# A change to a kernel

A Trainium2 kernel in raw Bass. Each change is traced through the code before it is run; then its result is given, and at the end why.

## The inputs

From the reference program:

~~~python
D_MODEL = 1024
BATCH = 1
SEQ = 512
DEPTH = 2
CHUNK = 64
Q_BLOCK = 128
EPS = 1e-6
D_PLE = 256
D_FF = 2816
A_HEADS = 8
A_KV_HEADS = 2
A_HEAD_DIM = 64
A_WINDOW = 128
A_WINDOW_CHUNKS = A_WINDOW // CHUNK
S5_CH = 256
S5_GROUP = 16
S5_GROUPS = S5_CH // S5_GROUP
S5_STATE = 64
C_HEADS = 8
C_HEAD_DIM = 64
C_Q_RANK = 256
C_KV_RANK = 128
IDX_HEADS = 4
IDX_DIM = 64
TOPK_MAX = 256
D_HEADS = 4
D_HEAD_DIM = 64
EV_WIDTHS = (A_HEADS * A_HEAD_DIM, A_KV_HEADS * A_HEAD_DIM, A_KV_HEADS * A_HEAD_DIM, S5_CH)
EV_IN = A_HEADS * A_HEAD_DIM + 2 * A_KV_HEADS * A_HEAD_DIM + S5_CH
EV_OUT = A_HEADS * A_HEAD_DIM + S5_CH
OD_WIDTHS = (C_Q_RANK, C_KV_RANK, IDX_DIM, IDX_HEADS,
             2 * D_HEADS * D_HEAD_DIM, 2 * D_HEADS * D_HEAD_DIM, 2 * D_HEADS * D_HEAD_DIM)
OD_IN = C_Q_RANK + C_KV_RANK + IDX_DIM + IDX_HEADS + 6 * D_HEADS * D_HEAD_DIM
OD_OUT = C_HEADS * C_HEAD_DIM + 2 * D_HEADS * D_HEAD_DIM
kernel_name = 'hybrid_streaming_encoder'
~~~

The reference program's inputs, by name, type and shape:

~~~text
x: float32 [1, 512, 1024]
p: float32 [2, 1, 512, 256]
norms: float32 [2, 4, 1024]
ffn_w_gate: float32 [2, 2, 1024, 2816]
ffn_w_up: float32 [2, 2, 1024, 2816]
ffn_w_down: float32 [2, 2, 2816, 1024]
ple_w_gate: float32 [2, 1024, 1024]
ple_w_proj: float32 [2, 256, 1024]
ev_w_in: float32 [1, 1024, 1024]
ev_w_out: float32 [1, 768, 1024]
a_sinks: float32 [1, 8]
s5_lam_re: float32 [1, 16, 64]
s5_lam_im: float32 [1, 16, 64]
s5_log_dt: float32 [1, 16]
s5_b_re: float32 [1, 16, 64, 16]
s5_b_im: float32 [1, 16, 64, 16]
s5_c_re: float32 [1, 16, 16, 64]
s5_c_im: float32 [1, 16, 16, 64]
s5_d: float32 [1, 16, 16]
s5_w_glu: float32 [1, 256, 256]
od_w_in: float32 [1, 1024, 1988]
od_w_out: float32 [1, 1024, 1024]
c_q_norm: float32 [1, 256]
c_kv_norm: float32 [1, 128]
c_w_uq: float32 [1, 256, 512]
c_w_uk: float32 [1, 128, 8, 64]
c_w_uv: float32 [1, 128, 8, 64]
c_w_qidx: float32 [1, 256, 256]
d_lam_q1: float32 [1, 64]
d_lam_k1: float32 [1, 64]
d_lam_q2: float32 [1, 64]
d_lam_k2: float32 [1, 64]
d_head_norm: float32 [1, 128]
final_norm: float32 [1024]
~~~

## The kernel

This version passes the check below. Parts that the changes do not touch are left out, as marked.

~~~python
from contextlib import ExitStack
import math
import concourse.bass as bass
from concourse import mybir
F32 = mybir.dt.float32
F32R = mybir.dt.float32r
I32 = mybir.dt.int32
ACT = mybir.ActivationFunctionType
ALU = mybir.AluOpType
AX_X = mybir.AxisListType.X
MULT, ADD, SUB = ALU.mult, ALU.add, ALU.subtract
P = 128
D = 1024
T = 512
FF = 2816
KD = D // P
NF = FF // P
BLOCKS = 8
SLOTS = 4
AHEAD = 2
EPS = 1e-6
GROUP = 4
QB = 128
NQ = T // QB
CH = 64
HD = 64
SCALE = HD ** -0.5
HEADS = 8
MASKED = -1e30
LOWEST = -3e38
# ... lines 31 to 33 left out
NORMS = 9
S5_G, S5_P, S5_N = 16, 16, 64
S5_J = S5_G // 2
S5_L = 8
# ... lines 38 to 43 stand in the diff
           FFN_UP + FFN_DOWN, OD_IN, OD_OUT, FFN_UP + FFN_DOWN, len(PLE_ORDER))
STARTS = tuple(sum(LENGTHS[:i]) for i in range(len(LENGTHS) + 1))
CHUNKS = STARTS[-1]
# ... lines 47 to 49 left out
IDX = 4
# ... lines 51 to 64 left out
SELECTS = {4: 1, 6: 1, 7: 5, 8: 5, 9: 4, 10: 4, 11: 4, 12: 3, 13: 4, 14: 1}
GROUP_SELECTS = {12: 2, 13: 2, 14: 2, 15: 2, 16: 2, 17: 2, 18: 1, 19: 1, 20: 1, 21: 1, 22: 1, 23: 1, 24: 1,
                 25: 1, 26: 1, 27: 1}
STEPS = ROUNDS + 2
# ... lines 69 to 89 left out
def encoder(nc, A, out):
    with ExitStack() as ctx:
        def sb(name, shape, dt=F32):
            where = nc.sbuf_base
            return ctx.enter_context(nc.sbuf_tensor(name, shape, dt)), where
        def sem(name):
            return ctx.enter_context(nc.semaphore(name))
        h, _ = sb("h", [P, KD, T])
        x_hi, at_x = sb("x_hi", [P, KD, T], F32R)
# ... lines 99 to 113 stand in the diff
        gains, _ = sb("gains", [P, NORMS, KD])
        eps, _ = sb("eps", [P, 1])
        s5_par, _ = sb("s5_par", [P, 3, S5_J])
        sc, _ = sb("sc", [P, 40, S5_J])
        stat, _ = sb("stat", [P, 8, 16])
        job, at_job = sb("job", [P, 4, 64])
        params, _ = sb("params", [P, 16])
        tile_bytes = T * 4
        def over(name, shape, where, dt=F32):
            return nc.alloc_sbuf_tensor_at(name, shape, dt, offset=where)
# ... lines 124 to 195 left out
        lam_prod = over("lam_prod", [P, 2, HD], at_lo + 4 * tile_bytes)
        o_d = over("o_d", [P, 4, T], at_hi + 4 * tile_bytes)
        unused = over("unused", [P, 4, T], at_lo + 4 * tile_bytes)
        q_t = over("q_t", [P, 4, T], at_x)
        k_t = over("k_t", [P, 4, T], at_x + 8192)
# ... lines 201 to 206 stand in the diff
        result = over("result", [P, KD, T], free_lo)
        first_sq = over("first_sq", [P, KD, T], free_lo)
        ps = ctx.enter_context(nc.psum_tensor("ps", [P, 8, T], F32))
        scratch_u = nc.dram_tensor("scratch_u", [S5_G * S5_P, S5_L, S5_C], F32).ap()
        scratch_y = nc.dram_tensor("scratch_y", [S5_G * S5_P, S5_L, S5_C], F32).ap()
        raw_loaded = [sem(f"raw_loaded{i}") for i in range(SLOTS)]
        hi_ready = sem("hi_ready")
        split_ready = sem("split_ready")
        chunk_used = sem("chunk_used")
# ... lines 216 to 223 left out
        sum_step = sem("sum_step")
# ... lines 225 to 227 left out
        rstd_ready = sem("rstd_ready")
# ... lines 229 to 236 left out
        x_free = sem("x_free")
        stored = sem("stored")
# ... lines 239 to 247 stand in the diff
        tab_taps = sem("tab_taps")
        tab_zero = sem("tab_zero")
# ... lines 250 to 271 left out
        def slot_of(first, j):
            return (first + j) % SLOTS
        def turn_of(first, j, i=0):
            return i + (first + j) // SLOTS
        def split_hi(act, first, j, i=0):
            if isinstance(i, int) and first + 4 * i + j >= CHUNKS:
                return
            slot = slot_of(first, j)
            act.wait_ge(raw_loaded[slot], turn_of(first, j, i) * 16 + 16)
            if not isinstance(i, int) or first + 4 * i + j >= SLOTS:
                act.wait_ge(chunk_used, i * 4 + (first + j - SLOTS + 1))
            act.activation(w_hi[:, slot], raw[:, slot], ACT.Copy).then_inc(hi_ready, 1)
        def split_lo(dve, first, j, i=0):
            if isinstance(i, int) and first + 4 * i + j >= CHUNKS:
                return
            slot = slot_of(first, j)
# ... lines 288 to 293 stand in the diff
            return KD * (n - 1) + k + 1
        AFTER = 8
# ... lines 296 to 298 left out
        def gained_lo(dve, n, k):
# ... lines 300 to 302 left out
            dve.scalar_tensor_tensor(out=x_lo[:, k], in0=h[:, k], scalar=gains[:, n, k:k + 1],
                                     in1=x_hi[:, k].bitcast(F32), op0=MULT, op1=SUB)\
               .then_inc(x_lo_ready, 1)
        def reciprocal_root(dve, n):
            dve.wait_ge(std_ready, n + 1)
# ... lines 308 to 314 stand in the diff
            def up(i, b):
# ... lines 316 to 326 stand in the diff
            def two_tiles(i, peeled=False):
                split_lo(dve, first, AHEAD, i)
                split_lo(dve, first, AHEAD + 1, i)
                if peeled and n == 0:
                    split_lo(dve, first, AHEAD + 2, i)
                if peeled:
                    reciprocal_root(dve, n)
                gate(i, 0)
                if not peeled or n:
                    split_lo(dve, first, AHEAD + 2, i)
                up(i, 0)
                split_lo(dve, first, AHEAD + 3, i)
                gate(i, 1)
# ... lines 340 to 349 stand in the diff
                    dve.wait_ge(tile_done, 3 * (2 * q + group) + d + 1)
                else:
                    dve.wait_ge(chunk_used, first + steps * (group + 1))
                dve.scalar_tensor_tensor(out=h[:, k], in0=ps[:, (4, 0)[group] + d], scalar=scale,
                                         in1=h[:, k], op0=MULT, op1=ADD).then_inc(h_ready, 1)
# ... lines 355 to 369 stand in the diff
                split_lo(dve, first, AHEAD + steps + j)
                if j < GROUP:
                    update(j)
                    if j:
                        low(j - 1)
                elif j - GROUP < len(beside):
                    beside[j - GROUP](dve)
                if after and j == AFTER:
                    after(dve)
            for k in range(min(steps, GROUP), KD):
                update(k)
                low(k - 1)
            low(KD - 1)
        def embedding_lo(dve, layer):
            dve.wait_ge(p_hi_ready, layer + 1)
            dve.tensor_tensor(p_lo[:], p_raw[:], p_hi[:].bitcast(F32), SUB).then_inc(p_ready, 1)
        def ple_dve(dve, layer, n, first, last=False):
            def finish_halves(k):
                for half in range(2):
                    cols = slice(half * T // 2, (half + 1) * T // 2)
                    dve.wait_ge(ple_gate, KD * layer + k + 1 + half)
                    dve.tensor_tensor(t2[:, k % 2, cols], ps[:, 4 + k % GROUP, cols],
                                      t1[:, k % 2, cols], MULT).then_inc(ple_term, 1)
                    dve.wait_ge(ple_term, KD * layer + k + 1 + half)
# ... lines 394 to 401 left out
            for j, what in enumerate(PLE_ORDER):
                if what != "G1":
                    split_lo(dve, first, AHEAD + j)
                if what[0] == "G":
# ... lines 406 to 415 left out
                    if last and k == KD - 1:
                        for half in range(2):
                            cols = slice(half * T // 2, (half + 1) * T // 2)
# ... lines 419 to 527 left out
        LAM = 30
# ... lines 529 to 672 left out
        S5_EARLY = {0: s5_angles_dve, 2: s5_zero_order_dve, 3: s5_inputs_dve, 4: s5_powers_dve,
                    5: lambda dve: (s5_rotor_start_dve(dve), s5_rotor_dve(dve, 1)),
                    6: lambda dve: s5_rotor_dve(dve, 2), 7: lambda dve: s5_rotor_dve(dve, 4),
                    8: lambda dve: s5_rotor_dve(dve, 8), 9: lambda dve: s5_rotor_dve(dve, 16),
                    10: lambda dve: s5_rotor_dve(dve, 32)}
        S5_BESIDE = (lambda dve: s5_table_dve(dve, 0), lambda dve: s5_table_dve(dve, 1), lambda dve: s5_outputs_dve(dve, 0),
                     lambda dve: s5_outputs_dve(dve, 1))
# ... lines 680 to 701 left out
                dve.tensor_tensor(glu[:, t], glu[:, t], y_act[:, t], MULT).then_inc(s5["prod_done"], 1)
# ... lines 703 to 711 left out
        def od_dve(dve):
# ... lines 713 to 879 left out
            for j in range(OD_IN):
# ... lines 881 to 897 left out
                left = SELECTS.get(j, 0)
# ... lines 899 to 926 left out
            dve.wait_ge(split_ready, first + OD_IN + 4)
# ... lines 928 to 944 left out
        def _(dve):
            dve.wait_ge(gains_loaded, 16)
            for k in range(KD):
                gained_lo(dve, 0, k)
                if k == 0:
                    split_lo(dve, 0, 0)
# ... lines 951 to 968 stand in the diff
            dve.wait_ge(end["rstd"], 1)
            blocks = [P, NQ, QB]
            dve.tensor_tensor(t1[:, 0].rearrange("p (m q) -> p m q", m=NQ),
                              ident[:].unsqueeze(1).to_broadcast(blocks),
# ... lines 973 to 979 left out
        def _(sp):
            sp.dma_start(gains[:], A["gains"]).then_inc(gains_loaded, 16)
            for slot in range(SLOTS):
                sp.dma_start(raw[:, slot], A["weights"][slot]).then_inc(raw_loaded[slot], 16)
# ... lines 984 to 988 left out
            def load(place):
                sp.wait_ge(split_ready, place - SLOTS + 1)
# ... lines 991 to 1029 left out
            after = -(-STARTS[8] // SLOTS)
# ... lines 1031 to 1035 left out
            rows = out.rearrange("(k p) t -> p k t", p=P)
# ... lines 1037 to 1040 left out
            sp.dma_start(rows[:, 0:POOL_OUT], result[:, 0:POOL_OUT]).then_inc(stored, 16)
            sp.wait_ge(stored, 16 * KD // 2)
        def sum_squares(pool, n, between=None):
            done = sums_before(n)
            if n == 0:
                for k in range(1, KD):
                    pool.wait_ge(first_squared, k + 1)
                    if k > 1:
                        pool.wait_ge(sum_step, k - 1)
                    pool.tensor_tensor(sumsq[:], first_sq[:, 0] if k == 1 else sumsq[:],
                                       first_sq[:, k], ADD).then_inc(sum_step, 1)
                return
            for k in range(KD - 1 if n == NORMS - 1 else KD):
# ... lines 1054 to 1056 left out
                if k == 0:
                    pool.wait_ge(ssq_ready, n)
                    pool.tensor_tensor(sumsq[:], h[:, 0], h[:, 0], MULT).then_inc(sum_step, 1)
                    done += 1
                    continue
                pool.tensor_tensor(square[:, k % 2], h[:, k], h[:, k], MULT).then_inc(sum_step, 1)
                pool.wait_ge(sum_step, done + 1)
# ... lines 1064 to 1069 stand in the diff
                              (c0_im, "s5_c_im")):
                pool.dma_start(dst[:], A[name]).then_inc(tab_in, 16)
        def placed_zero(pool):
            pool.wait_ge(chunk_used, STARTS[0] + FFN_UP + NF // 2 + 6)
            pool.memset(placed[:], 0.0).then_inc(tab_zero, 1)
        def ev_pool(pool):
# ... lines 1076 to 1079 left out
            for m in range(NQ):
                if m == 2:
                    pool.wait_ge(chunk_used, STARTS[2])
                    pool.dma_start(w_glu[:], A["w_glu"]).then_inc(glu_loaded, 16)
                pool.wait_ge(ev["recip"], m + 1)
                pool.tensor_tensor(prob[m % 2][:], prob[m % 2][:],
                                   stat[:, 4 + m % 2, 0:HEADS].unsqueeze(2)
                                   .to_broadcast([P, HEADS, P]), MULT).then_inc(ev["normed"], 1)
        def load_embedding(pool, layer, segment):
            pool.wait_ge(chunk_used, STARTS[segment + 1] - NF // 2 + 3)
            pool.dma_start(p_raw[:], A["pT"][layer].rearrange("(k p) t -> p k t", p=P))\
                .then_inc(p_loaded, 16)
        def od_pool(pool):
# ... lines 1093 to 1115 left out
            def d_scale(i):
                pool.wait_ge(od_s["d_rstd"], 1)
                blocks = o_d[:, i].rearrange("p (m d) -> p m d", m=NQ)
                pool.tensor_tensor(blocks, blocks, stat[:, 5, NQ * i:NQ * i + NQ].unsqueeze(2)
                                   .to_broadcast([P, NQ, P]), MULT).then_inc(od_s["d_scaled"], 1)
# ... lines 1121 to 1129 left out
        def _(pool):
# ... lines 1131 to 1133 left out
            pool.memset(ident[:], 0.0).then_inc(const_ready, 1)
            pool.wait_ge(const_ready, 4)
            pool.affine_select(out=ident[:], in_=ident[:], compare_op=ALU.not_equal, fill=1.0,
# ... lines 1137 to 1153 stand in the diff
            for k in range(POOL_OUT):
                pool.tensor_scalar(result[:, k], h[:, k], gains[:, 8, k:k + 1], None, MULT)\
                    .then_inc(end["gained"], 1)
            pool.wait_ge(end["copied"], 1)
            pool.wait_ge(end["gained"], POOL_OUT)
# ... lines 1159 to 1161 left out
        def root(act, n):
            act.wait_ge(ssq_ready, n + 1)
            act.activation(std[:], ps[:, 3 if n in (3, 7) else 4], ACT.Sqrt, bias=eps[:, 0:1],
                           scale=1.0 / D).then_inc(std_ready, 1)
        def gained_hi(act, n, k):
            if n == 0:
                act.wait_ge(h_loaded[k // 2], 16)
            else:
                act.wait_ge(h_ready, tiles_before(n, k))
# ... lines 1171 to 1182 stand in the diff
                if split or not peeled:
                    split_hi(act, first, AHEAD, i)
                    split_hi(act, first, AHEAD + 1, i)
# ... lines 1186 to 1191 stand in the diff
                    split_hi(act, first, AHEAD + 2, i)
                product_hi(i * 2, 0)
# ... lines 1194 to 1212 stand in the diff
                split_hi(act, first, AHEAD + steps + j)
                if j < GROUP and n < NORMS - 1:
                    gained_hi(act, n, j)
                if after and j == at:
                    after(act)
            if then:
                then(act)
            if n < NORMS - 1:
                for k in range(min(steps, GROUP), KD):
                    gained_hi(act, n, k)
        def embedding_hi(act, layer):
            act.wait_ge(p_loaded, 16 * (layer + 1))
            act.activation(p_hi[:], p_raw[:], ACT.Copy).then_inc(p_hi_ready, 1)
        def ple_act(act, layer, n, first, last=False):
            for j, what in enumerate(PLE_ORDER):
                if what != "G1":
                    split_hi(act, first, AHEAD + j)
                if what[0] == "G":
# ... lines 1231 to 1238 left out
                    if last and k == KD - 1:
                        for half in range(2):
                            cols = slice(half * T // 2, (half + 1) * T // 2)
# ... lines 1242 to 1250 left out
        def s5_turned_act(act):
            for half in range(4):
                act.wait_ge(tab_pe, half + 1)
                dst = (w_re, w_im)[half // 2]
                act.activation(dst[:, 4 * (half % 2):4 * (half % 2) + 4],
                               ps[:, 4 + half].rearrange("p (j q) -> p j q", j=4), ACT.Copy)\
                   .then_inc(tab_act, 1)
        def s5_taps_act(act):
            act.wait_ge(tab_pe, 5)
            act.activation(taps[:], ps[0:S5_P, 4:8].rearrange("p b (g x) -> p (b g) x", g=4),
                           ACT.Copy).then_inc(tab_taps, 1)
# ... lines 1262 to 1317 left out
            def gate(t):
                act.wait_ge(s5["glu_done"], t + 1)
                if t == 0:
                    act.wait_ge(y_moved, 32)
                act.activation(glu[:, t], ps[:, t], ACT.Sigmoid).then_inc(s5["gate_ready"], 1)
# ... lines 1323 to 1459 left out
        def _(act):
# ... lines 1461 to 1471 left out
            for k in range(KD):
                act.activation(first_sq[:, k], h[:, k], ACT.Square).then_inc(first_squared, 1)
                if k in (0, 3, 7):
                    split_hi(act, STARTS[0], 1 + k // 3)
            act.wait_ge(const_ready, 5)
            ffn_up_act(act, 0, 0, STARTS[0], split=False)
            def angles(act):
# ... lines 1479 to 1496 stand in the diff
                cols = slice(half * T // 2, (half + 1) * T // 2)
                act.wait_ge(h_ready, tiles_before(8, KD - 1) + half)
                act.activation(std[:, cols], h[:, KD - 1, cols], ACT.Square)\
                   .then_inc(end["square"], 1)
            act.wait_ge(end["sums"], 1)
            act.activation(stat[:, 4, 0:NQ], ps[:, 0, 0:NQ], ACT.Sqrt, bias=eps[:, 0:1],
                           scale=1.0 / D).then_inc(end["std"], 1)
            act.wait_ge(end["spread"], 2)
            act.activation(rstd[:], ps[:, 2], ACT.Copy).then_inc(end["copied"], 1)
        def in_chunk(pe, first, j, bank, i=0, n=None, rhs=(x_hi, x_lo), between=None, freed=None,
                     rows=range(KD)):
            slot = slot_of(first, j)
            if n == 0:
                pe.wait_ge(hi_ready, 1)
            else:
                pe.wait_ge(split_ready, i * 4 + (first + j + 1))
            if n:
                pe.wait_ge(h_ready, tiles_before(n, GROUP))
            for k in rows:
                if between:
                    between(k)
                if n is not None:
                    pe.wait_ge(x_lo_ready, KD * n + k + 1)
                for part, (w, x) in enumerate(((w_hi, rhs[0]), (w_hi, rhs[1]), (w_lo, rhs[0]))):
                    if n == 0 and k == 0 and part == 2:
                        pe.wait_ge(split_ready, 1)
                    last = pe.matmul(ps[:, bank], w[:, slot, k], x[:, k],
                                     start=(k == 0 and part == 0), stop=(k == KD - 1 and part == 2))
                if freed and k < KD - 1:
                    last.then_inc(freed, 1)
            if rows[-1] == KD - 1:
                last.then_inc(chunk_used, 1)
        def down_chunk(pe, first, j, group, start, stop_, rhs_hi, rhs_lo, i=0, whole=True,
                       inside={}):
            slot = slot_of(first, j)
            pe.wait_ge(split_ready, i * 4 + (first + j + 1))
# ... lines 1533 to 1543 left out
            last.then_inc(chunk_used, 1)
        def squares(pe, n):
            pe.wait_ge(sum_step, sums_before(n + 1))
# ... lines 1547 to 1567 stand in the diff
                def rhs(a, m):
                    return lambda row: a[:, bass.ds((m * 2 + row) * T, T)]
                def static(a, m):
# ... lines 1571 to 1582 left out
                if steps > 8:
                    with pe.Fori(0, 2, 1) as i:
                        for j in range(4):
                            at = i * 4 + (1 + j)
# ... lines 1587 to 1594 left out
                    chunk(m)
                    m += 1
        def ffn_pe(pe, f, n, first, between={}):
# ... lines 1598 to 1604 stand in the diff
                k = int(what[1])
                if what[0] == "P":
                    if k == 0:
# ... lines 1608 to 1611 left out
                    slot = slot_of(first, j)
                    pe.wait_ge(split_ready, first + j + 1)
# ... lines 1614 to 1620 left out
                    last.then_inc(chunk_used, 1)
# ... lines 1622 to 1626 left out
                in_chunk(pe, first, j, k % GROUP, n=n if k == 0 else None,
                         freed=x_free if k == KD - 1 and n + 1 < NORMS - 1 else None)
# ... lines 1629 to 1649 left out
        def s5_taps_pe(pe):
            pe.wait_ge(tab, TAB["outputs"])
            pe.wait_ge(tab_act, 5)
            for j in range(S5_J):
                for whole in (False, True):
                    for part, (b, c0, c) in enumerate(((bb_re, c0_re, c_re), (bb_im, c0_im, c_im))):
                        for half in range(2):
                            rows = slice(S5_N * half, S5_N * half + S5_N)
# ... lines 1658 to 1938 left out
                out_tile(place, 4, d, od_part_bank(t), od_s["part"])
# ... lines 1940 to 2036 left out
        gate, up = (_out_tiles(np, g[n][i, j]) for n in ("ffn_w_gate", "ffn_w_up"))
# ... lines 2038 to 2040 left out
        gate = _out_tiles(np, g["ple_w_gate"][i])
# ... lines 2042 to 2065 left out
    gains = np.concatenate([g["norms"].reshape(8, D), g["final_norm"][None]], 0)
# ... lines 2067 to 2094 left out
~~~

## The check

Each version is built for the chip and then run in the instruction-level simulator with its race detector on. The run must end, and the outputs must be finite and agree with the reference within bounds. A version can fail by a data race, a semaphore race, a deadlock, NaN or inf, wrong values, a read of memory that it has not written, or a refusal by the build. The simulator fills memory that was never written with NaN and refuses most reads of bytes that still belong to an earlier tile.

## Change 1, to the kernel above

~~~diff
--- before.py
+++ after.py
@@ -38,6 +38,10 @@
 S5_C = T // S5_L
 S5_T = 2
 FFN_UP, FFN_DOWN = 2 * NF, NF
+PLAIN = 4
+FAST = NF - PLAIN
+HALF = T // 2
+KH = KD // 2
 EV_IN, EV_OUT, OD_IN, OD_OUT = 8, 6, 16, 8
 PLE_ORDER = ("P0", "G0", "G1", "G2", "G3", "G4", "P1", "G5", "G6", "G7")
 LENGTHS = (FFN_UP + FFN_DOWN, EV_IN, EV_OUT, FFN_UP + FFN_DOWN, len(PLE_ORDER),
@@ -99,15 +103,15 @@
         x_lo, at_x_lo = sb("x_lo", [P, KD, T], F32R)
         act_hi, at_hi = sb("act_hi", [P, NF * T], F32R)
         act_lo, at_lo = sb("act_lo", [P, NF * T], F32R)
-        raw, _ = sb("raw", [P, SLOTS, BLOCKS, P])
-        w_hi, _ = sb("w_hi", [P, SLOTS, BLOCKS, P], F32R)
-        w_lo, _ = sb("w_lo", [P, SLOTS, BLOCKS, P], F32R)
+        raw, at_raw = sb("raw", [P, SLOTS, BLOCKS, P])
+        w_hi, at_w_hi = sb("w_hi", [P, SLOTS, BLOCKS, P], F32R)
+        w_lo, at_w_lo = sb("w_lo", [P, SLOTS, BLOCKS, P], F32R)
         t1, at_t1 = sb("t1", [P, 2, T])
         t2, at_t2 = sb("t2", [P, 2, T])
         square, at_square = sb("square", [P, 2, T])
-        rstd, _ = sb("rstd", [P, T])
         std, at_std = sb("std", [P, T])
         sumsq, at_sumsq = sb("sumsq", [P, T])
+        rstd, _ = sb("rstd", [P, T])
         ident, _ = sb("ident", [P, P])
         ones, _ = sb("ones", [P, P])
         minus, _ = sb("minus", [P, 1])
@@ -201,6 +205,16 @@
         v_h = over("v_h", [P, 4, T], at_x_lo)
         sm = [over(f"sm{i}", [P, T], a) for i, a in enumerate(
             (at_t1, at_t1 + 2048, at_t2, at_t2 + 2048, at_square, at_square + 2048))]
+        raw_half = over("raw_half", [P, 2 * SLOTS, T], at_raw)
+        wf_hi = over("wf_hi", [P, 2 * SLOTS, T], at_w_hi, F32R)
+        wf_lo = over("wf_lo", [P, 2 * SLOTS, T], at_w_lo, F32R)
+        w_sum = over("w_sum", [P, 4, T], at_square)
+        act_f = over("act_f", [P, NF * T], at_lo)
+        xn = over("xn", [P, KD, T], at_lo + 6 * tile_bytes)
+        x_sum = over("x_sum", [P, 4, KH, HALF], at_lo + 14 * tile_bytes)
+        xs_hi = over("xs_hi", [P, 4, KH, HALF], at_hi + 6 * tile_bytes, F32R)
+        xs_lo = over("xs_lo", [P, 4, KH, HALF], at_hi + 14 * tile_bytes, F32R)
+        part_sum = over("part_sum", [P, 4, T], at_x)
         p_raw = over("p_raw", [P, PLE_K, T], at_hi)
         p_hi = over("p_hi", [P, PLE_K, T], at_hi + 2 * tile_bytes, F32R)
         p_lo = over("p_lo", [P, PLE_K, T], at_hi + 4 * tile_bytes, F32R)
@@ -239,9 +253,11 @@
         out_ready = sem("out_ready")
         end = {n: sem(f"end_{n}") for n in ("square", "sums", "std", "rstd", "diag", "spread",
                                             "copied", "gained", "out")}
-        ffn_sems = [{n: sem(f"ffn{i}_{n}") for n in (
+        ffn_sems = {n: sem(f"ffn_{n}") for n in (
             "gate_scaled", "silu_done", "up_scaled", "prod_done", "act_hi_ready", "act_ready")}
-            for i in range(4)]
+        fast = {n: sem(f"fast_{n}") for n in (
+            "x_gained", "x_normed", "x_sums", "x_passed", "x_hi", "x_ready", "w_sums", "t_hi",
+            "t_ready", "product", "copied")}
         tab = sem("tab")
         tab_act = sem("tab_act")
         tab_pe = sem("tab_pe")
@@ -288,6 +304,21 @@
             dve.wait_ge(hi_ready, i * 4 + (first + j + 1))
             dve.tensor_tensor(w_lo[:, slot], raw[:, slot], w_hi[:, slot].bitcast(F32), SUB)\
                .then_inc(split_ready, 1)
+        def counted(each, f, i, b, n):
+            return i * (2 * each) + (each * (b - PLAIN + FAST * f) + n)
+        def halves_of(first, b):
+            turn = 2 * (first % SLOTS)
+            t2 = (turn + 4) % (2 * SLOTS)
+            t4 = t2 + 1 + b % 2
+            return {"own": slice(turn, turn + 2), "B11": turn, "B21": turn + 1,
+                    "T13": slice((turn + 2), (turn + 4)), "T1": turn + 2, "T3": turn + 3,
+                    "T24": slice(t2, t4 + 1, t4 - t2), "T2": t2, "T4": t4,
+                    "B22": (turn + 7) % (2 * SLOTS)}
+        def banks_of(b):
+            return ((5, 6, 7), (0, 1, 2))[b % 2]
+        def quarter(a, o):
+            rows = slice(0, KH) if o == 4 else slice(KH, KD)
+            return a[:, rows, slice(HALF, T) if o == 6 else slice(0, HALF)]
         def z_base(n):
             return 0 if n == 1 else EV_IN
         def tiles_before(n, k):
@@ -308,7 +339,7 @@
             dve.reciprocal(rstd[:], std[:]).then_inc(rstd_ready, 1)
             dve.wait_ge(rstd_ready, n + 1)
         def ffn_up_dve(dve, f, n, first):
-            s = ffn_sems[f]
+            s = ffn_sems
             def gate(i, b):
                 dve.wait_ge(chunk_used, i * 4 + (first + 2 * b + 1))
                 dve.tensor_tensor(t1[:, b], ps[:, 2 * b], rstd[:], MULT).then_inc(s["gate_scaled"], 1)
@@ -316,11 +347,11 @@
                 dve.wait_ge(chunk_used, i * 4 + (first + 2 * b + 2))
                 dve.tensor_tensor(t2[:, b], ps[:, 2 * b + 1], rstd[:], MULT)\
                    .then_inc(s["up_scaled"], 1)
-                dve.wait_ge(s["up_scaled"], i * 2 + (b + 1))
-                dve.wait_ge(s["silu_done"], i * 2 + (b + 1))
+                dve.wait_ge(s["up_scaled"], i * 2 + (b + 1) + NF * f)
+                dve.wait_ge(s["silu_done"], i * 2 + (b + 1) + NF * f)
                 dve.tensor_tensor(t2[:, b], t2[:, b], t1[:, b], MULT).then_inc(s["prod_done"], 1)
             def low(i, b):
-                dve.wait_ge(s["act_hi_ready"], i * 2 + (b + 1))
+                dve.wait_ge(s["act_hi_ready"], i * 2 + (b + 1) + NF * f)
                 span = bass.ds((i * 2 + b) * T, T)
                 dve.tensor_tensor(act_lo[:, span], t2[:, b], act_hi[:, span].bitcast(F32), SUB)\
                    .then_inc(s["act_ready"], 1)
@@ -340,10 +371,124 @@
                 low(i, 0)
                 up(i, 1)
                 low(i, 1)
+            def weight_sums(i, b):
+                slot = slot_of(first, 2 * b)
+                own = raw_half[:, 2 * slot:2 * slot + 4]
+                for k in range(2):
+                    dve.wait_ge(raw_loaded[slot + k], turn_of(first, 2 * b + k, i) * 16 + 16)
+                dve.tensor_tensor(w_sum[:, 0:2], own[:, 0:4:3],
+                                  own[:, 2].unsqueeze(1).to_broadcast([P, 2, T]), ADD)\
+                   .then_inc(fast["w_sums"], 1)
+                dve.wait_ge(fast["w_sums"], counted(3, f, i, b, 1))
+                dve.tensor_tensor(w_sum[:, 2], w_sum[:, 0], own[:, 3], ADD)\
+                   .then_inc(fast["w_sums"], 1)
+                dve.wait_ge(fast["w_sums"], counted(3, f, i, b, 2))
+                dve.tensor_tensor(w_sum[:, 3], w_sum[:, 2], own[:, 1], ADD)\
+                   .then_inc(fast["w_sums"], 1)
+            def sums_lo(i, b, which):
+                at = halves_of(first, b)[("T24", "T13")[which]]
+                src = w_sum[:, 2:4] if which == 0 else w_sum[:, 0:2]
+                dve.wait_ge(fast["t_hi"], counted(2, f, i, b, which + 1))
+                dve.tensor_tensor(wf_lo[:, at], src, wf_hi[:, at].bitcast(F32), SUB)\
+                   .then_inc(fast["t_ready"], 1)
+            def own_lo(i, b, which):
+                slot = slot_of(first, 2 * b)
+                at = halves_of(first, b)[("own", "B22")[which]]
+                src = raw_half[:, 2 * slot:2 * slot + 2] if which == 0 else raw_half[:, 2 * slot + 3]
+                dve.wait_ge(hi_ready, i * 4 + (first + 2 * b + which + 1))
+                dve.tensor_tensor(wf_lo[:, at], src, wf_hi[:, at].bitcast(F32), SUB)\
+                   .then_inc(split_ready, 1)
+            def gate_left(i, b):
+                dve.wait_ge(fast["product"], counted(5, f, i, b, 4))
+                dve.wait_ge(fast["copied"], counted(4, f, i, b, 1))
+                dve.tensor_tensor(t1[:, b % 2, 0:HALF], ps[:, banks_of(b)[1], 0:HALF],
+                                  part_sum[:, 0, HALF:], ADD).then_inc(s["gate_scaled"], 1)
+            def up_right(i, b):
+                dve.wait_ge(fast["copied"], counted(4, f, i, b, 4))
+                dve.tensor_tensor(t2[:, b % 2, HALF:], part_sum[:, 3, HALF:], part_sum[:, 1, HALF:],
+                                  ADD)
+            def up_left(i, b):
+                dve.wait_ge(chunk_used, i * 4 + (first + 2 * b + 1))
+                dve.tensor_tensor(t2[:, b % 2, 0:HALF], ps[:, banks_of(b)[2], 0:HALF],
+                                  part_sum[:, 2, HALF:], ADD).then_inc(s["up_scaled"], 1)
+            def product(i, b):
+                dve.wait_ge(s["up_scaled"], i * 2 + (b + 1) + NF * f)
+                dve.wait_ge(s["silu_done"], i * 2 + (b + 1) + NF * f)
+                dve.scalar_tensor_tensor(out=act_f[:, bass.ds((i * 2 + b) * T, T)],
+                                         in0=t2[:, b % 2], scalar=-1.0, in1=t1[:, b % 2],
+                                         op0=MULT, op1=MULT).then_inc(s["prod_done"], 1)
+            def residual_sums():
+                done = 4 * f
+                right, left = slice(HALF, T), slice(0, HALF)
+                upper, lower = slice(0, KH), slice(KH, KD)
+                dve.wait_ge(fast["x_normed"], 2 * f + 2)
+                dve.tensor_tensor(x_sum[:, 0], xn[:, lower, right], xn[:, upper, right], SUB)\
+                   .then_inc(fast["x_sums"], 1)
+                dve.tensor_tensor(x_sum[:, 2], xn[:, upper, left], xn[:, upper, right], SUB)\
+                   .then_inc(fast["x_sums"], 1)
+                dve.wait_ge(fast["x_sums"], done + 1)
+                dve.scalar_tensor_tensor(out=x_sum[:, 1], in0=x_sum[:, 0], scalar=-1.0,
+                                         in1=xn[:, upper, left], op0=MULT, op1=SUB)\
+                   .then_inc(fast["x_sums"], 1)
+                dve.wait_ge(fast["x_sums"], done + 3)
+                dve.scalar_tensor_tensor(out=x_sum[:, 3], in0=x_sum[:, 1], scalar=-1.0,
+                                         in1=xn[:, lower, left], op0=MULT, op1=SUB)\
+                   .then_inc(fast["x_sums"], 1)
+            def residual_lo(o):
+                dve.wait_ge(fast["x_hi"], 7 * f + o + 1)
+                if o < 4:
+                    dst, src, hi = xs_lo[:, o], x_sum[:, o], xs_hi[:, o]
+                else:
+                    dst, src, hi = (quarter(a, o) for a in (x_lo, xn, x_hi))
+                dve.tensor_tensor(dst, src, hi.bitcast(F32), SUB).then_inc(fast["x_ready"], 1)
+            def fast_tile(i, b, more=True, down=False):
+                if more:
+                    weight_sums(i, b + 1)
+                    sums_lo(i, b + 1, 0)
+                gate_left(i, b)
+                if more:
+                    own_lo(i, b + 1, 0)
+                if down:
+                    split_lo(dve, first, FFN_UP)
+                up_right(i, b)
+                if more:
+                    sums_lo(i, b + 1, 1)
+                    own_lo(i, b + 1, 1)
+                if down:
+                    split_lo(dve, first, FFN_UP + 1)
+                up_left(i, b)
+                product(i, b)
             two_tiles(0, peeled=True)
-            with dve.Fori(1, NF // 2, 1) as i:
-                two_tiles(i)
-        def down_dve(dve, n, first, steps, q, scale, after=None, early={}, beside=(), split=0):
+            split_lo(dve, first, 6)
+            split_lo(dve, first, 7)
+            weight_sums(2, 0)
+            residual_sums()
+            for o in range(4):
+                residual_lo(o)
+            own_lo(2, 0, 0)
+            gate(1, 0)
+            up(1, 0)
+            sums_lo(2, 0, 1)
+            gate(1, 1)
+            low(1, 0)
+            sums_lo(2, 0, 0)
+            for o in range(4, 7):
+                residual_lo(o)
+            up(1, 1)
+            own_lo(2, 0, 1)
+            low(1, 1)
+            with dve.Fori(PLAIN // 2, NF // 2 - 1, 1) as i:
+                fast_tile(i, 0)
+                fast_tile(i, 1)
+            fast_tile(NF // 2 - 1, 0)
+            fast_tile(NF // 2 - 1, 1, more=False, down=True)
+        def down_dve(dve, n, first, steps, q, scale, after=None, early={}, beside=(), split=0, f=None):
+            def act_low(t):
+                s = ffn_sems
+                dve.wait_ge(s["act_hi_ready"], t + 1 + NF * f)
+                span = slice(t * T, (t + 1) * T)
+                dve.tensor_tensor(act_lo[:, span], act_f[:, span], act_hi[:, span].bitcast(F32), SUB)\
+                   .then_inc(s["act_ready"], 1)
             def update(k):
                 group, d = divmod(k, GROUP)
                 if d < GROUP - 1:
@@ -355,15 +500,11 @@
             def low(k):
                 if n < NORMS - 1:
                     gained_lo(dve, n, k)
-            loops = 0 if early else steps // 4
-            if loops > 1:
-                with dve.Fori(0, loops, 1) as i:
-                    for j in range(4):
-                        split_lo(dve, first, AHEAD + j, i)
-            else:
-                loops = 0
-            for j in range(4 * loops + split, steps):
+            for j in range(split, steps):
                 split_lo(dve, first, AHEAD + j)
+                if f is not None:
+                    for t in range(PLAIN + 2 * j, min(PLAIN + 2 * j + 2, NF)):
+                        act_low(t)
                 if j in early:
                     early[j](dve)
             for j in range(steps):
@@ -951,18 +1092,18 @@
             split_lo(dve, 0, 1)
             ffn_up_dve(dve, 0, 0, STARTS[0])
             down_dve(dve, 1, STARTS[0] + FFN_UP, NF // 2, 0, 0.5,
-                     early=S5_EARLY, beside=S5_BESIDE)
+                     early=S5_EARLY, beside=S5_BESIDE, f=0)
             ev_in_dve(dve, 1, STARTS[1])
             ev_dve(dve)
             down_dve(dve, 2, STARTS[2], EV_OUT // 2, 1, 1.0, split=2)
             ffn_up_dve(dve, 1, 2, STARTS[3])
-            down_dve(dve, 3, STARTS[3] + FFN_UP, NF // 2, 2, 0.5, lambda v: embedding_lo(v, 0))
+            down_dve(dve, 3, STARTS[3] + FFN_UP, NF // 2, 2, 0.5, lambda v: embedding_lo(v, 0), f=1)
             ple_dve(dve, 0, 3, STARTS[4])
             ffn_up_dve(dve, 2, 4, STARTS[5])
-            down_dve(dve, 5, STARTS[5] + FFN_UP, NF // 2, 3, 0.5)
+            down_dve(dve, 5, STARTS[5] + FFN_UP, NF // 2, 3, 0.5, f=2)
             od_dve(dve)
             ffn_up_dve(dve, 3, 6, STARTS[8])
-            down_dve(dve, 7, STARTS[8] + FFN_UP, NF // 2, 5, 0.5, lambda v: embedding_lo(v, 1))
+            down_dve(dve, 7, STARTS[8] + FFN_UP, NF // 2, 5, 0.5, lambda v: embedding_lo(v, 1), f=3)
             ple_dve(dve, 1, 7, STARTS[9], last=True)
             dve.wait_ge(end["std"], 1)
             dve.reciprocal(stat[:, 5, 0:NQ], stat[:, 4, 0:NQ]).then_inc(end["rstd"], 1)
@@ -1064,6 +1205,14 @@
                 pool.tensor_tensor(sumsq[:], sumsq[:], square[:, k % 2], ADD).then_inc(sum_step, 1)
                 done += 2
                 pool.wait_ge(sum_step, done)
+        def normalised(pool, f, n):
+            pool.wait_ge(rstd_ready, n + 1)
+            for half in range(2):
+                rows = slice(KH * half, KH * half + KH)
+                pool.wait_ge(fast["x_gained"], KD * f + KH * half + KH)
+                pool.tensor_tensor(xn[:, rows], xn[:, rows],
+                                   rstd[:].unsqueeze(1).to_broadcast([P, KH, T]), MULT)\
+                    .then_inc(fast["x_normed"], 1)
         def s5_loads(pool):
             pool.wait_ge(chunk_used, STARTS[0] + FFN_UP)
             for dst, name in ((b_re, "s5_b_re"), (b_im, "s5_b_im"), (c0_re, "s5_c_re"),
@@ -1137,17 +1286,21 @@
                                base=0, pattern=[[-1, P]], channel_multiplier=1)\
                 .then_inc(const_ready, 1)
             sum_squares(pool, 0)
+            normalised(pool, 0, 0)
             s5_loads(pool)
             sum_squares(pool, 1, placed_zero)
             pool.wait_ge(chunk_used, STARTS[1])
             ev_pool(pool)
             sum_squares(pool, 2)
+            normalised(pool, 1, 2)
             load_embedding(pool, 0, 3)
             sum_squares(pool, 3)
             sum_squares(pool, 4)
+            normalised(pool, 2, 4)
             sum_squares(pool, 5)
             od_pool(pool)
             sum_squares(pool, 6)
+            normalised(pool, 3, 6)
             load_embedding(pool, 1, 8)
             sum_squares(pool, 7)
             sum_squares(pool, 8)
@@ -1171,12 +1324,12 @@
             act.activation(x_hi[:, k], h[:, k], ACT.Copy, scale=gains[:, n, k:k + 1])\
                .then_inc(x_hi_ready, 1)
         def ffn_up_act(act, f, n, first, split=True):
-            s = ffn_sems[f]
+            s = ffn_sems
             def silu(tile, b):
-                act.wait_ge(s["gate_scaled"], tile + 1)
+                act.wait_ge(s["gate_scaled"], tile + 1 + NF * f)
                 act.activation(t1[:, b], t1[:, b], ACT.Silu).then_inc(s["silu_done"], 1)
             def product_hi(tile, b):
-                act.wait_ge(s["prod_done"], tile + 1)
+                act.wait_ge(s["prod_done"], tile + 1 + NF * f)
                 act.activation(act_hi[:, bass.ds(tile * T, T)], t2[:, b], ACT.Copy)\
                    .then_inc(s["act_hi_ready"], 1)
             def two_tiles(i, peeled=False):
@@ -1186,6 +1339,7 @@
                 if not split and peeled:
                     split_hi(act, first, AHEAD + 2, i)
                 if peeled:
+                    gained()
                     root(act, n)
                 silu(i * 2, 0)
                 if split or not peeled:
@@ -1194,19 +1348,110 @@
                 split_hi(act, first, AHEAD + 3, i)
                 silu(i * 2 + 1, 1)
                 product_hi(i * 2 + 1, 1)
+            def gained():
+                if n == 0:
+                    act.wait_ge(sum_step, KD - 1)
+                for k in range(KD):
+                    act.activation(xn[:, k], h[:, k], ACT.Copy, scale=gains[:, n, k:k + 1])\
+                       .then_inc(fast["x_gained"], 1)
+            def own_hi(i, b, which):
+                slot = slot_of(first, 2 * b)
+                at = halves_of(first, b)[("own", "B22")[which]]
+                src = raw_half[:, 2 * slot:2 * slot + 2] if which == 0 else raw_half[:, 2 * slot + 3]
+                act.wait_ge(raw_loaded[slot + which], turn_of(first, 2 * b + which, i) * 16 + 16)
+                if isinstance(i, int) and 2 * i + b == PLAIN:
+                    act.wait_ge(chunk_used, first + (5, 8)[which])
+                elif which == 0:
+                    act.wait_ge(fast["product"], counted(5, f, i, b - 1, 4))
+                else:
+                    act.wait_ge(chunk_used, i * 4 + (first + 2 * b - 1))
+                act.activation(wf_hi[:, at], src, ACT.Copy).then_inc(hi_ready, 1)
+            def sums_hi(i, b, which):
+                at = halves_of(first, b)[("T24", "T13")[which]]
+                src = w_sum[:, 2:4] if which == 0 else w_sum[:, 0:2]
+                if isinstance(i, int) and 2 * i + b == PLAIN:
+                    act.wait_ge(chunk_used, first + (7, 6)[which])
+                else:
+                    act.wait_ge(fast["product"], counted(5, f, i, b - 1, (3, 5)[which]))
+                act.wait_ge(fast["w_sums"], counted(3, f, i, b, (3, 1)[which]))
+                act.activation(wf_hi[:, at], src, ACT.Copy).then_inc(fast["t_hi"], 1)
+            def copy_part(i, b, which):
+                bank = banks_of(b)[(0, 2, 0, 0)[which]]
+                act.wait_ge(fast["product"], counted(5, f, i, b, (1, 2, 3, 5)[which]))
+                act.wait_ge(s["up_scaled" if which else "gate_scaled"], i * 2 + b + NF * f)
+                act.activation(part_sum[:, which, HALF:], ps[:, bank, 0:HALF],
+                               ACT.Copy).then_inc(fast["copied"], 1)
+            def silu_left(i, b):
+                act.wait_ge(s["gate_scaled"], i * 2 + (b + 1) + NF * f)
+                act.activation(t1[:, b % 2, 0:HALF], t1[:, b % 2, 0:HALF], ACT.Silu)
+            def silu_right(i, b):
+                act.wait_ge(chunk_used, i * 4 + (first + 2 * b + 2))
+                act.wait_ge(s["prod_done"], i * 2 + (b - 1) + NF * f)
+                act.activation(t1[:, b % 2, HALF:], ps[:, banks_of(b)[0], 0:HALF], ACT.Silu)\
+                   .then_inc(s["silu_done"], 1)
+            def residual_hi(o):
+                if o < 4:
+                    act.wait_ge(fast["x_sums"], 4 * f + (1, 3, 3, 4)[o])
+                    dst, src = xs_hi[:, o], x_sum[:, o]
+                else:
+                    if o == 4:
+                        act.wait_ge(fast["x_passed"], (KD - 1) * f + KH)
+                    else:
+                        act.wait_ge(chunk_used, first + 2 * PLAIN)
+                    dst, src = (quarter(a, o) for a in (x_hi, xn))
+                act.activation(dst, src, ACT.Copy).then_inc(fast["x_hi"], 1)
+            def fast_tile(i, b, more=True, down=False):
+                copy_part(i, b, 0)
+                copy_part(i, b, 1)
+                copy_part(i, b, 2)
+                if more:
+                    sums_hi(i, b + 1, 0)
+                    own_hi(i, b + 1, 0)
+                if down:
+                    act.wait_ge(fast["product"], counted(5, f, i, b, 4))
+                    split_hi(act, first, FFN_UP)
+                copy_part(i, b, 3)
+                if more:
+                    sums_hi(i, b + 1, 1)
+                if down:
+                    split_hi(act, first, FFN_UP + 1)
+                silu_left(i, b)
+                if more:
+                    own_hi(i, b + 1, 1)
+                silu_right(i, b)
             two_tiles(0, peeled=True)
-            with act.Fori(1, NF // 2, 1) as i:
-                two_tiles(i)
-        def down_act(act, n, first, steps, after=None, at=AFTER, split=0, early={}, then=None):
-            loops = 0 if early else steps // 4
-            if loops > 1:
-                with act.Fori(0, loops, 1) as i:
-                    for j in range(4):
-                        split_hi(act, first, AHEAD + j, i)
-            else:
-                loops = 0
-            for j in range(4 * loops + split, steps):
+            split_hi(act, first, 6)
+            split_hi(act, first, 7)
+            for o in range(4):
+                residual_hi(o)
+            own_hi(2, 0, 0)
+            silu(2, 0)
+            sums_hi(2, 0, 1)
+            product_hi(2, 0)
+            silu(3, 1)
+            sums_hi(2, 0, 0)
+            for o in range(4, 7):
+                residual_hi(o)
+            own_hi(2, 0, 1)
+            product_hi(3, 1)
+            with act.Fori(PLAIN // 2, NF // 2 - 1, 1) as i:
+                fast_tile(i, 0)
+                fast_tile(i, 1)
+            fast_tile(NF // 2 - 1, 0)
+            fast_tile(NF // 2 - 1, 1, more=False, down=True)
+        def down_act(act, n, first, steps, after=None, at=AFTER, split=0, early={}, then=None, f=None):
+            def act_high(t):
+                s = ffn_sems
+                span = slice(t * T, (t + 1) * T)
+                act.wait_ge(s["prod_done"], t + 1 + NF * f)
+                if t >= 6:
+                    act.wait_ge(chunk_used, first - 1)
+                act.activation(act_hi[:, span], act_f[:, span], ACT.Copy).then_inc(s["act_hi_ready"], 1)
+            for j in range(split, steps):
                 split_hi(act, first, AHEAD + j)
+                if f is not None:
+                    for t in range(PLAIN + 2 * j, min(PLAIN + 2 * j + 2, NF)):
+                        act_high(t)
                 if j in early:
                     early[j](act)
             for j in range(steps):
@@ -1479,18 +1724,18 @@
                 act.wait_ge(tab, TAB["angles"])
                 act.activation(sc[:, SIN:SIN + 4], sc[:, SIN:SIN + 4], ACT.Sin).then_inc(tab_act, 1)
             down_act(act, 1, STARTS[0] + FFN_UP, NF // 2, early={1: angles},
-                     then=lambda a: (s5_turned_act(a), s5_taps_act(a)))
+                     then=lambda a: (s5_turned_act(a), s5_taps_act(a)), f=0)
             ev_in_act(act, 1, STARTS[1])
             ev_act(act)
             down_act(act, 2, STARTS[2], EV_OUT // 2, split=2)
             ffn_up_act(act, 1, 2, STARTS[3])
-            down_act(act, 3, STARTS[3] + FFN_UP, NF // 2, lambda a: embedding_hi(a, 0))
+            down_act(act, 3, STARTS[3] + FFN_UP, NF // 2, lambda a: embedding_hi(a, 0), f=1)
             ple_act(act, 0, 3, STARTS[4])
             ffn_up_act(act, 2, 4, STARTS[5])
-            down_act(act, 5, STARTS[5] + FFN_UP, NF // 2)
+            down_act(act, 5, STARTS[5] + FFN_UP, NF // 2, f=2)
             od_act(act)
             ffn_up_act(act, 3, 6, STARTS[8])
-            down_act(act, 7, STARTS[8] + FFN_UP, NF // 2, lambda a: embedding_hi(a, 1))
+            down_act(act, 7, STARTS[8] + FFN_UP, NF // 2, lambda a: embedding_hi(a, 1), f=3)
             ple_act(act, 1, 7, STARTS[9], last=True)
             act.activation(stat[:, 6, 0:1], eps[:, 0:1], ACT.Sqrt)
             for half in range(2):
@@ -1547,21 +1792,57 @@
             pe.matmul(ps[:, 3 if n in (3, 7) else 4], ones[:], sumsq[:], start=True, stop=True)\
               .then_inc(ssq_ready, 1)
         def ffn_up_pe(pe, f, n, first):
-            s = ffn_sems[f]
+            s = ffn_sems
             if n == 4:
                 for rows in (range(KD - 1), range(KD - 1, KD)):
                     for j in range(2):
                         in_chunk(pe, first, j, j, n=n, rows=rows)
                 squares(pe, n)
-            for j in range(2 if n == 4 else 0, 4):
-                in_chunk(pe, first, j, j, n=n if j == 0 else None)
+            for j in range(2 if n == 4 else 0, 2 * PLAIN):
+                if j >= 4:
+                    pe.wait_ge(s["up_scaled"] if j % 2 else s["gate_scaled"], j // 2 - 1)
+                in_chunk(pe, first, j, j % 4, n=n if j == 0 else None,
+                         freed=fast["x_passed"] if j == 2 * PLAIN - 1 else None)
                 if j == (1 if n else 2):
                     squares(pe, n)
-            with pe.Fori(1, NF // 2, 1) as i:
-                for j in range(4):
-                    tile = i * 2 + j // 2
-                    pe.wait_ge(s["up_scaled"] if j % 2 else s["gate_scaled"], tile - 1)
-                    in_chunk(pe, first, j, j, i)
+            def product(bank, at, hi, lo, start, stop, done):
+                for k in range(KH):
+                    cols = slice(k * P, (k + 1) * P)
+                    for part, (w, x) in enumerate(((wf_hi, hi), (wf_hi, lo), (wf_lo, hi))):
+                        last = pe.matmul(ps[:, bank, 0:HALF], w[:, at, cols], x[:, k],
+                                         start=(start and k == 0 and part == 0),
+                                         stop=(stop and k == KH - 1 and part == 2),
+                                         skip_group_check=True)
+                last.then_inc(done, 1)
+            def fast_tile(i, b):
+                first_bank, left_bank, right_bank = banks_of(b)
+                at = halves_of(first, b)
+                def mixed(o):
+                    return xs_hi[:, o], xs_lo[:, o]
+                def plain(o):
+                    return quarter(x_hi, o), quarter(x_lo, o)
+                pe.wait_ge(split_ready, i * 4 + (first + 2 * b + 1))
+                pe.wait_ge(fast["x_ready"], 7 * f + 5)
+                pe.wait_ge(s["silu_done"], i * 2 + (b - 1) + NF * f)
+                product(first_bank, at["B11"], *plain(4), True, False, fast["product"])
+                pe.wait_ge(fast["t_ready"], counted(2, f, i, b, 2))
+                pe.wait_ge(s["up_scaled"], i * 2 + (b - 1) + NF * f)
+                product(right_bank, at["T1"], *mixed(0), True, False, fast["product"])
+                pe.wait_ge(fast["copied"], counted(4, f, i, b, 1))
+                product(first_bank, at["T2"], *mixed(1), False, False, fast["product"])
+                pe.wait_ge(fast["x_ready"], 7 * f + 6)
+                pe.wait_ge(s["gate_scaled"], i * 2 + (b - 1) + NF * f)
+                product(left_bank, at["B21"], *plain(5), True, True, fast["product"])
+                pe.wait_ge(fast["copied"], counted(4, f, i, b, 3))
+                product(first_bank, at["T3"], *mixed(2), False, False, fast["product"])
+                pe.wait_ge(split_ready, i * 4 + (first + 2 * b + 2))
+                product(right_bank, at["B22"], *mixed(3), False, True, chunk_used)
+                pe.wait_ge(fast["x_ready"], 7 * f + 7)
+                pe.wait_ge(fast["copied"], counted(4, f, i, b, 4))
+                product(first_bank, at["T4"], *plain(6), False, True, chunk_used)
+            with pe.Fori(PLAIN // 2, NF // 2, 1) as i:
+                fast_tile(i, 0)
+                fast_tile(i, 1)
         def down_pe(pe, first, steps, ready, between={}, tiles=None, inside={}):
             for group in range(2):
                 begin = first + steps * group
@@ -1598,7 +1879,7 @@
             ffn_up_pe(pe, f, n, first)
             pe.wait_ge(std_ready, n + 1)
             def ready(pe, m):
-                pe.wait_ge(ffn_sems[f]["act_ready"], m * 2 + 2)
+                pe.wait_ge(ffn_sems["act_ready"], m * 2 + 2 + NF * f)
             down_pe(pe, first + FFN_UP, NF // 2, ready, between)
         def ple_pe(pe, layer, n, first):
             for j, what in enumerate(PLE_ORDER):
~~~

### Trace

1. The hunks in order.
   - Constants PLAIN=4, FAST=18, HALF=256, KH=4.
   - `raw`, `w_hi` and `w_lo` get named addresses, and `rstd` moves behind `sumsq`.
   - Overlays: `raw_half`, `wf_hi/lo`, `w_sum` (from `at_square`), `act_f`, `xn`, `x_sum` (`at_lo`), `xs_hi/lo` (`at_hi`), `part_sum` (`at_x`).
   - One `ffn_sems` set replaces four, and a `fast` set is added.
   - Helpers: `counted`, `halves_of`, `banks_of`, `quarter`.
   - DVE: `NF * f` offsets, fast-tile functions, a peeled section, a loop from trip 2, and `act_low` inside `down_dve`.
   - Pool: `normalised`.
   - ACT: the mirror of the DVE part.
   - PE: eight plain chunks, then seven half-width products per tile in banks 5,6,7 or 0,1,2.

2. Do the overlays fit? `w_sum` is 4*2048 = 8192 bytes: `square` 4096, `std` 2048, `sumsq` 2048. The swap of `rstd` makes these adjacent. `xn` takes tiles 6..13 of `act_lo`, and `x_sum` (4*4*256 floats = 8 tiles) takes 14..21, the last of 22. `xs_hi` and `xs_lo` do the same in `act_hi`. `part_sum` writes only columns HALF.. of rows 0..3 of `x_hi`, a quadrant that `quarter` never selects. These fit.

3. Is the arithmetic right? Write W0,W1 for the gate halves, W2,W3 for the up halves, and UL,UR,LL,LR for the quarters.
   - `w_sum` holds W0+W2, W2+W3, W0+W2+W3 and the sum of all four.
   - `x_sum` holds LR-UR, UR-LR-UL, UL-UR and UL+LR-UR-LL.
   - The first bank ends as W0·UL + (W0+W2+W3)(UR-LR-UL) + (W2+W3)(UL-UR) + ΣW·LR = W0·UR + W1·LR, the right half of gate.
   - The right bank plus part 2 gives -(W2·UL+W3·LL), and parts 1 and 3 give -(W2·UR+W3·LR). `scalar=-1.0` in `product` restores the sign.

   The values are right.

4. Does PE overwrite plain banks for f>=1? The wait `j // 2 - 1` has no `NF * f`, so at f=1 the counter of 22 already meets it. For n!=0, however, DVE issues `gate(i, 0)` before the split of chunk 4, `up(i, 0)` before chunk 5, and both b=1 reads before chunks 6 and 7. VectorE is strict FIFO as the Trainium skill's tensor-engine page states. `in_chunk` waits `split_ready`, `first + j + 1`, so those reads come first. At f=0 the printed wait itself counts correctly. No conflict follows.

5. Are weight halves overwritten early? The own halves lie on chunk 4's slot, and `own_hi` waits `first + 5`. T13 lies on chunk 5's slot (wait +6), T24 on chunk 6's (+7), B22 in chunk 7's (+8). At the end, chunk 44 overwrites B11/B21 of tile 21 after `counted(5, f, i, b, 4)`, the B21 product. Chunk 45 follows `copy_part(i, b, 3)`, which waits for T3. All close.

6. Are the fast banks reused safely? Tile 5 takes banks 0,1,2. Bank 0 waits `silu_done` >= 4, and bank 2 waits `up_scaled` >= 4. These cover the plain reads of tiles 2 and 3. A middle tile, 10, needs tile 8's readers finished: counts of 9 on `silu_done`, `up_scaled` and `gate_scaled`, and these are the waits. Reads in the middle of accumulation are ordered by `copied` 1, 3 and 4; the Trainium skill's PSUM page allows such synchronised reads.

7. Does the peeled section between plain and fast tiles make progress at f=0? DVE order: `own_lo(2, 0, 0)`, `gate(1, 0)`, `up(1, 0)`, `sums_lo(2, 0, 1)`, `gate(1, 1)`, `low(1, 0)`, `sums_lo(2, 0, 0)`. ACT order: `own_hi(2, 0, 0)`, `silu(2, 0)`, `sums_hi(2, 0, 1)`, `product_hi(2, 0)`, `silu(3, 1)`, `sums_hi(2, 0, 0)`.
   - `own_hi(2,0,0)` waits `chunk_used` 5; plain chunk 4 finishes, so it passes. `own_lo` follows.
   - `gate(1, 0)` makes `gate_scaled` 3. `silu(2, 0)` waits 3 and runs, and `up(1, 0)` completes with `prod_done` 3.
   - ACT's `sums_hi(2, 0, 1)` waits `chunk_used` 6 and `w_sums` 1, then raises `t_hi` from 0 to 1.
   - ACT's `product_hi(2, 0)` waits `prod_done` 3 and passes.
   - ACT's `silu(3, 1)` waits `gate_scaled`, `tile + 1 + NF * f` = 4.

8. Which DVE instruction gives `gate_scaled` 4? The earlier increments are `gate(0,0)`, `gate(0,1)` and `gate(1,0)`, so the fourth is `gate(1, 1)`. It stands behind `sums_lo(2, 0, 1)` on DVE. That function waits `dve.wait_ge(fast["t_hi"], counted(2, f, i, b, which + 1))`. With i=2, b=0, which=1, f=0 the value is 2*4 + 2*(0-4+0) + 2 = 2.

9. Can `t_hi` reach 2 another way? Its only increment is in `sums_hi`. One call has run; the second, `sums_hi(2, 0, 0)`, stands behind `silu(3, 1)` on ACT. Thus DVE waits for `t_hi` 2 ahead of `gate(1, 1)`, while ACT waits for `gate_scaled` 4 ahead of the increment to 2. Neither queue can pass its wait, and no other engine raises either semaphore. The steady loop has no such trouble: there which=0 comes first and the formula `which + 1` matches the order. The peeled section reverses that order.

10. Could PE, Pool or SP break it? PE's fast tile waits `t_ready` 2, which DVE has not raised. Pool's `s5_loads` waits `chunk_used` 44. Neither feeds the two waits.

11. Other places, briefly. `normalised` counts `x_gained` 8f+4 and 8f+8, which match. `residual_hi` waits 1,3,3,4 match the order 0,2,1,3 in which `x_sum` is written. Whether S5 tables share the `part_sum` bytes lies in left-out lines, and would matter only after the block.

12. The forecast: in the first FFN, DVE stops at `sums_lo(2, 0, 1)` and ACT at `silu(3, 1)`, on every schedule. No fault found on the printed lines comes earlier, so a hang is expected.

Verdict before the run: it deadlocks (chance of passing: 3 in 100).

### Result

The version read memory that it had not written, or went out of bounds.

~~~text
RuntimeError: Attempt to read data for sbuf tensor raw_half_141 (id: 122) accessed memory that's potentially conflicting with
  - raw (line 98, 
~~~

## Trying a fix

The message refuses a read through `raw_half` because its bytes conflict with `raw`; the rest is cut. The weight loads write `raw[:, slot]`. `raw_half` is a second tensor placed at `at_raw`, and nothing printed writes through it, so its first read, in `weight_sums(2, 0)`, meets bytes that belong to `raw`. The declaration of `raw_half` set it off. Its readers need half-slot indexing of `raw` itself; a rearranged view mends `weight_sums`, `own_lo` and `own_hi` together. The other new overlays are written under their own names before reading. The hang of steps 7 to 9 lies behind this fault: ACT first calls `sums_hi(2, 0, 1)`, yet DVE waits for count 2. For that tile the count must follow the call order, 1 for `which=1` and 2 for `which=0`.

~~~diff
--- before.py
+++ after.py
@@ -206,5 +206,5 @@
         sm = [over(f"sm{i}", [P, T], a) for i, a in enumerate(
             (at_t1, at_t1 + 2048, at_t2, at_t2 + 2048, at_square, at_square + 2048))]
-        raw_half = over("raw_half", [P, 2 * SLOTS, T], at_raw)
+        raw_half = raw[:].rearrange("p s (h b) q -> p (s h) (b q)", h=2)
         wf_hi = over("wf_hi", [P, 2 * SLOTS, T], at_w_hi, F32R)
         wf_lo = over("wf_lo", [P, 2 * SLOTS, T], at_w_lo, F32R)
@@ -389,5 +389,6 @@
                 at = halves_of(first, b)[("T24", "T13")[which]]
                 src = w_sum[:, 2:4] if which == 0 else w_sum[:, 0:2]
-                dve.wait_ge(fast["t_hi"], counted(2, f, i, b, which + 1))
+                peeled_tile = isinstance(i, int) and 2 * i + b == PLAIN
+                dve.wait_ge(fast["t_hi"], counted(2, f, i, b, 2 - which if peeled_tile else which + 1))
                 dve.tensor_tensor(wf_lo[:, at], src, wf_hi[:, at].bitcast(F32), SUB)\
                    .then_inc(fast["t_ready"], 1)
~~~

The view has the same shape, eight halves of 512 columns, and reads under the name that the loads write. No space is added. In the peeled tile DVE now waits for 1, then 2, so `gate(1, 1)` can run and ACT passes `silu(3, 1)`; PE still waits for both `t_ready` increments. The remaining risk is a race or overlap with regions in left-out lines, such as the S5 tables, and the untested accumulation in the fast banks. Chance of passing: 66 in 100.

The patched version passed the check.

The run confirms the two hunks together: the refusal is gone and the peeled section ends; no run tested either alone, and the patched version was not run on a chip. The view quiets the check over the same bytes; the count takes away a deadlock in the program. No overlap is given up. PE's `j // 2 - 1` still lacks `NF * f`, so from f=1 step 4's order, not this wait, holds those chunks back.

## Why change 1 failed

The check's stated rule decides the first fault: the simulator refuses most reads of bytes that still belong to an earlier tile, and the message names `raw` as the tensor in conflict. Before the change, `split_hi` and `split_lo` read through `raw[:, slot]`, the name that the loads write. The data had landed: `weight_sums` and `own_hi` wait on `raw_loaded` and `own_lo` on `hi_ready`, so there only the checker objects. The second fault's rule: a count names how many increments have happened, not which call made them.

The trace in hindsight. Step 2 asked "Do the overlays fit?", added bytes and closed with "These fit". It never asked who writes `raw_half` under that name; step 1 had listed it, and the load line `sp.dma_start(raw[:, slot], ...)` showed the refusal before the run.

Steps 8 and 9 hold on recount: 2*4 + 2*(0-4+0) + 2 = 2, while `t_hi` stands at 1 and the second increment is behind `silu(3, 1)`. The failing run stopped earlier on DVE, so it never reached that wait, and step 12's "No fault found on the printed lines comes earlier" passed over a fault that those lines show. The patched version asks for 2 - 1 = 1 at the first call and 2 - 0 = 2 at the second.

To carry over. When a change lays a new named tensor over a live buffer, find for each name the line that writes it under that name before its first read; matching addresses and sizes do not satisfy this checker, while a rearranged view of the same tensor does.
